# A change to a kernel

A Trainium2 kernel in Tile for eight cores. Each change is traced through the code before it is run; then its result is given, and at the end why.

## The inputs

From the reference program:

~~~python
D_MODEL = 1024
BATCH = 1
SEQ = 256
DEPTH = 1
CHUNK = 64
Q_BLOCK = 128
POOL_WINDOWS = (2, 4, 8, 16)
N_POOL_GROUPS = len(POOL_WINDOWS)
POOL_WIDTH = D_MODEL // 2
POOL_GROUP = POOL_WIDTH // N_POOL_GROUPS
N_HEADS = 4
HEAD_DIM = D_MODEL // 16
V_HEAD_DIM = 2 * HEAD_DIM
QK_WIDTH = N_HEADS * 2 * HEAD_DIM
ATTN_WIDTH = N_HEADS * V_HEAD_DIM
ROT_DIM = HEAD_DIM // 4
ROPE_THETA = 500000.0
N_BRANCHES = 2
IN_WIDTH = POOL_WIDTH + 2 * QK_WIDTH + ATTN_WIDTH + N_BRANCHES * D_MODEL
N_EXPERTS = 32
TOP_K = 4
D_EXPERT = D_MODEL
SWIGLU_LIMIT = 7.0
SWIGLU_ALPHA = 1.702
NORM_EPS = 1e-6
kernel_name = "hybrid_pool_diffattn_moe_block"
_drawn_inputs = setup_float32
def setup_float32(seed: int = 0) -> dict:
    key = jax.random.key(0)
    ks = jax.random.split(key, 26)
    f32 = jnp.float32
    nrm = lambda k, shape, sc: jax.random.normal(k, shape, f32) * sc
    L, D, E, F = DEPTH, D_MODEL, N_EXPERTS, D_EXPERT
    return {
        "x": nrm(ks[0], (BATCH, SEQ, D), 1.0),
        "mix_norm_g": 1.0 + nrm(ks[1], (L, D), 0.05),
        "w_in": nrm(ks[2], (L, D, IN_WIDTH), D ** -0.5),
        "b_branch_gate": nrm(ks[3], (L, N_BRANCHES * D), 0.02),
        "pool_w": nrm(ks[4], (L, N_POOL_GROUPS, POOL_GROUP, POOL_GROUP), POOL_GROUP ** -0.5),
        "pool_scale": 1.0 + nrm(ks[5], (L, POOL_WIDTH), 0.1),
        "pool_up": nrm(ks[6], (L, POOL_WIDTH, D), POOL_WIDTH ** -0.5),
        "q_norm_g": 1.0 + nrm(ks[7], (L, HEAD_DIM), 0.05),
        "k_norm_g": 1.0 + nrm(ks[8], (L, HEAD_DIM), 0.05),
        "lambda_q1": nrm(ks[9], (L, HEAD_DIM), 0.1),
        "lambda_k1": nrm(ks[10], (L, HEAD_DIM), 0.1),
        "lambda_q2": nrm(ks[11], (L, HEAD_DIM), 0.1),
        "lambda_k2": nrm(ks[12], (L, HEAD_DIM), 0.1),
        "subln_g": 1.0 + nrm(ks[13], (L, V_HEAD_DIM), 0.05),
        "attn_up": nrm(ks[14], (L, ATTN_WIDTH, D), ATTN_WIDTH ** -0.5),
        "w_out": nrm(ks[15], (L, D, D), D ** -0.5),
        "ffn_norm_g": 1.0 + nrm(ks[16], (L, D), 0.05),
        "router_w": nrm(ks[17], (L, D, E), D ** -0.5),
        "router_b": nrm(ks[18], (L, E), 0.01),
        "exp_w_gate": nrm(ks[19], (L, E, D, F), D ** -0.5),
        "exp_b_gate": nrm(ks[20], (L, E, F), 0.02),
        "exp_w_up": nrm(ks[21], (L, E, D, F), D ** -0.5),
        "exp_b_up": nrm(ks[22], (L, E, F), 0.02),
        "exp_w_down": nrm(ks[23], (L, E, F, D), F ** -0.5),
        "exp_b_down": nrm(ks[24], (L, E, D), 0.02),
    }
def setup_float32(seed=0):
    import zlib
    import numpy as np
    out = dict(_drawn_inputs(seed))
    spreads = {}
    factors = {'b_branch_gate': 3.16,
     'lambda_k1': 5.419,
     'exp_b_gate': 7.054,
     'exp_b_up': 8.0,
     'exp_b_down': 6.691}
    for name, (base, spread) in spreads.items():
        noise = np.random.default_rng([zlib.crc32(name.encode()), seed]).standard_normal(out[name].shape)
        drawn = base * np.exp(spread * noise) if base else spread * noise
        out[name] = __import__('jax').numpy.asarray(drawn.astype(out[name].dtype))
    for name, factor in factors.items():
        out[name] = (out[name] * factor).astype(out[name].dtype)
    return out
def setup_inputs():
    return {k: jnp.asarray(v).astype(jnp.bfloat16) for k, v in setup_float32(0).items()}
~~~

## The kernel

This version passes the check below. Parts that the changes do not touch are left out, as marked.

~~~python
import numpy as np
import ml_dtypes
import concourse.bass as bass
from concourse import mybir
from concourse.kernels.custom_comms.operand import get_peer_info
from concourse.libnrt import PhysicalAddress, logical_to_physical_core_id
BF = mybir.dt.bfloat16
F32 = mybir.dt.float32
ALU = mybir.AluOpType
ACTF = mybir.ActivationFunctionType
AX = mybir.AxisListType
ALL8 = ("core_a", "core_b", "hbm")
NE = 4
CAP = 64
ARMS = 512
THR = 64
EPS = 1e-6
DEPTH = 1 << 20
EARLY = 3 << 18
SHALLOW = ()
BLOCKS = ((0, 512), (512, 768), (768, 1024))
def input_shard_spec():
    return {
        "w_out": (None, ALL8[:2], None),
        "pool_up": (None, None, ALL8[:2]),
        "attn_up": (None, None, ALL8[:2]),
        "exp_w_gate": (None, ALL8, None, None),
        "exp_b_gate": (None, ALL8, None),
        "exp_w_up": (None, ALL8, None, None),
        "exp_b_up": (None, ALL8, None),
        "exp_w_down": (None, ALL8, None, None),
        "exp_b_down": (None, ALL8, None),
    }
def _tables():
    bf = ml_dtypes.bfloat16
    core = np.zeros((8, 128, 352), np.float32)
# ... lines 37 to 75 left out
    for j in range(4):
        msk[j, 384 + 32 * j:416 + 32 * j] = 1.0
    return core.astype(bf), com, msk.astype(bf)
def kernel(tc, ins, outs):
    nc = tc.nc
# ... lines 81 to 88 left out
    with ExitStack() as st:
        cp = st.enter_context(tc.sbuf_pool(name="const", bufs=1))
        rp = st.enter_context(tc.sbuf_pool(name="recv", bufs=1))
        wp = st.enter_context(tc.sbuf_pool(name="wts", bufs=1))
        pp = st.enter_context(tc.psum_pool(name="ps", bufs=1))
        def bank(i, shape, dt=F32, name="pb"):
            return pp.tile(shape, dt, name=f"{name}", tag=f"bank{i}")
        every = rp.tile([128, 8, 128], BF, name="every")
        big = rp.tile([128, 2048], BF, name="big")
        rs1 = rp.tile([128, 2, 1024], BF, name="rs1")
        H2 = rp.tile([128, 4, 2, 256], BF, name="H2")
        comb4 = rp.tile([128, 2, 4], F32, name="comb4")
# ... lines 101 to 104 left out
        rs2 += [rp.tile([128, 2, hi - lo], BF, name=f"rs2_{lo}")[:] for lo, hi in blocks[1:]]
        outg += [rp.tile([128, (hi - lo) // 128, 256], BF, name=f"outg_{lo}")[:] for lo, hi in blocks[1:]]
# ... lines 107 to 110 left out
        sems2 = [(cc.sems[5 + 2 * b], cc.sems[6 + 2 * b]) for b in range(len(blocks))]
        def send(sem, n, m, key, pieces):
            for arm in tc.SwitchCoreId([mybir.EngineType.Pool], n=ARMS):
                me = arm.logical % 8
                groups = {}
                for t in range(me - me % n, me - me % n + n):
                    to = PhysicalAddress.from_phys(
                        logical_to_physical_core_id(arm.logical - me + t, node_id_4=arm.node_id_4, trn_type="TRN2"),
                        node_id=arm.node_id_4)
                    reach = get_peer_info(arm.pa, to).peer_dma_mask if to != arm.pa else 0xFFFF
                    groups.setdefault((reach.bit_count(), key(t), reach), []).append(to)
                used, moves = 0, []
                for (_, k, reach), tos in sorted(groups.items(), key=lambda g: g[0]):
                    free = [e for e in range(16) if (reach & ~used) >> e & 1][:m]
                    assert len(free) == m
# ... lines 126 to 131 left out
        ones = cp.tile([128, 128], BF, name="ones")
        nc.vector.memset(ones[:], 1.0)
        half_c = cp.tile([128, 8], F32, name="half_c")
        nc.vector.memset(half_c[:], -0.5)
        epsc = cp.tile([128, 1], F32, name="epsc")
        nc.vector.memset(epsc[:], EPS)
        tl = cp.tile([128, 1], F32, name="tl")
        nc.scalar.activation(tl[:], epsc[:], ACTF.Sqrt)
        xt = cp.tile([128, 2, 1024], BF, name="xt", tag="A4", bufs=1)
        xr = ins["x"][0].rearrange("(h p) d -> p h d", p=128)
        nc.sync.dma_start(out=xt[:, 0, :], in_=xr[:, 0, :])
        comf = cp.tile([128, 144], F32, name="comf")
# ... lines 144 to 146 left out
        rows = cp.tile([28, 128], BF, name="rows")
# ... lines 148 to 150 left out
        rw = cp.tile([128, 4, 2, 32], BF, name="rw")
        nc.scalar.dma_start(out=rw[:].rearrange("p c j e -> p c (j e)"),
                          in_=ins["router_w"][0].rearrange("(c i j) e -> i c (j e)", c=4, j=2))
        rowg = cp.tile([3, 64], BF, name="rowg")
        rowb = cp.tile([8, 128], BF, name="rowb")
        nc.vector.memset(rowb[:], 0.0)
        ident = com[:, 0:128]
        onesf = cp.tile([128, 128], F32, name="onesf")
        nc.vector.memset(onesf[:], 1.0)
        ebias = cp.tile([128, 2, NE, 128], BF, name="ebias")
        bd = cp.tile([128, 1024], BF, name="bd")
# ... lines 162 to 164 left out
        wx = cp.tile([128, 8, 256], BF, name="wx", tag="q4", bufs=3)
        nc.sync.dma_start(out=wx[:], in_=w_in[:, :, bass.ds((pid % 4) * 512 + (pid // 4) * 256, 256)])
        core = cp.tile([128, 352], BF, name="core")
        nc.sync.dma_start(out=core[:], in_=t_core[bass.ds(pid, 1), :, :].rearrange("o p f -> p (o f)"))
        wg = cp.tile([128, 8, 256], BF, name="wg", tag="q4", bufs=3)
        nc.sync.dma_start(out=wg[:], in_=w_in[:, :, bass.ds((pid % 2) * 1024 + (pid // 2) * 256 + 2048, 256)])
        cf = comf[:, 96:144]
        msk = cp.tile([4, 512], BF, name="msk")
# ... lines 173 to 179 left out
        pw = cp.tile([128, 128], BF, name="pw")
        nc.sync.dma_start(out=pw[:], in_=ins["pool_w"][0, bass.ds(pid // 2, 1)].rearrange("o c d -> c (o d)"))
        up = cp.tile([128, 4, 256], BF, name="up")
# ... lines 183 to 187 left out
        wo = cp.tile([128, 2, 1024], BF, name="wo", tag="q4", bufs=3)
        nc.sync.dma_start(out=wo[:], in_=ins["w_out"][0].rearrange("(k p) d -> p k d", p=128))
        hG = [wp.tile([128, 1, 1024], BF, name=f"hG{i}", tag=f"hG{i}", bufs=1) for i in range(2)]
# ... lines 191 to 194 left out
        def load(key, shape, src):
            t = wp.tile(shape, BF, name="w_%s_%d_%d_%d" % key, tag="w", bufs=54)
            d = nc.sync.dma_start(out=t[:], in_=src)
            dmas.append((d.ins, shape[1] * shape[2] * 256))
            total = 0
            for prev, size in reversed(dmas):
                total += size
                if total > (EARLY if len(dmas) in SHALLOW else DEPTH):
                    tc.add_manual_dep(d.ins, prev.name, mybir.DependencyInfo(
                        mybir.DependencyClass.Sync, mybir.DependencyReason.DATA), reason="weight queue depth")
                    break
            wtiles[key] = t
        for e in range(NE):
# ... lines 208 to 212 left out
            if e < NE - 1:
                for q in range(8):
                    load(("d", e, q, 0), [128, 1, 1024], src[:, q:q + 1, :])
            else:
                for b, (lo, hi) in enumerate(blocks):
                    cuts = range(0, 9, 1024 // (hi - lo))
                    for f0, f1 in zip(cuts, cuts[1:]):
                        key = ("d", e, f0, 1000 + lo)
                        load(key, [128, f1 - f0, hi - lo], src[:, f0:f1, lo:hi])
                        for f in range(f0, f1):
                            wlast[lo, f] = wtiles[key][:, f - f0, :]
        def wdown(e, f, lo):
            if e < NE - 1:
                return wtiles["d", e, f, 0][:, 0, :], 0
            return wlast[lo, f], lo
        def after(d, e):
            tc.add_manual_dep(d.ins, e.ins.name, mybir.DependencyInfo(
                mybir.DependencyClass.NoSync, mybir.DependencyReason.DATA), reason="order")
            return d
        def after_h(d):
            return after(d, hd)
        def warm(n, d, b=7):
            pd = bank(b, [128, 256], name="pd")
            for _ in range(n):
                last = nc.tensor.matmul(pd[:], ones[:], core[:, 0:256], start=True, stop=True)
                if d is not None:
                    after(last, d)
            return last
        pd0 = bank(7, [128, 128], name="pd0")
        for _ in range(22):
            nc.tensor.matmul(pd0[:], ones[:], ones[:], start=True, stop=True)
        junk = cp.tile([128, 1024], BF, name="junk")
        ss1 = cp.tile([128, 2], F32, name="ss1")
        r1 = cp.tile([128, 2], F32, name="r1")
        def rsqrt_of(dst, ss, n, scale):
            nc.vector.tensor_scalar(dst, ss, scale, EPS, ALU.mult, ALU.add)
            return nc.gpsimd.tensor_tensor(dst, dst, half_c[0:dst.shape[0], 0:n], ALU.pow)
        colsT = cp.tile([128, 11], F32, name="colsT")
        gm1 = cp.tile([128, 8], F32, name="gm1")
        pc = bank(6, [128, 28], BF, name="pc")
        nc.tensor.transpose(pc[:], rows[:], ident[0:28, 0:28])
        nc.vector.tensor_scalar(gm1[:], pc[:, 0:8], -1.0, None, ALU.add)
        half_f = cp.tile([128, 8], F32, name="half_f")
        nc.vector.tensor_copy(half_f[:, 0:2], core[:, 256:258])
        nc.vector.tensor_copy(half_f[:, 2:8], core[:, 269:275])
        hT = [cp.tile([128, 2, 256], BF, name=f"hT{i}", tag=f"hx{i}", bufs=1) for i in range(4)]
        for a in range(8):
# ... lines 260 to 262 left out
            hd = nc.vector.tensor_copy(hT[a // 2][:, a % 2, :], pt[:])
            hs = nc.scalar.activation(hG[a // 2][:, a % 2, :], pt[:], ACTF.Copy, scale=gm1[:, a:a + 1])
        s3 = cp.tile([3, 128], BF, name="s3")
        nc.vector.tensor_copy(s3[:], core[0:3, 275:276].to_broadcast([3, 128]))
# ... lines 267 to 271 left out
        cm = cp.tile([128, 2, 24], F32, name="cm")
        cf16 = cf[:, 0:32].rearrange("p (h k) -> p h k", h=2)
        nc.vector.tensor_scalar(cm[:, :, 0:8], cf16[:, :, 0:8], half_f[:, 2:3], half_f[:, 3:4], ALU.mult, ALU.add)
        nc.vector.tensor_scalar(cm[:, :, 8:16], cf16[:, :, 8:16], half_f[:, 2:3], None, ALU.mult)
        nc.vector.tensor_scalar(cm[:, :, 16:24], cf[:, 32:48].rearrange("p (h k) -> p h k", h=2), half_f[:, 2:3],
                                None, ALU.mult)
        G = cp.tile([128, 2, 4, 64], F32, name="G", tag="t2", bufs=5)
        SN = cp.tile([128, 2, 4, 16], F32, name="SN")
# ... lines 280 to 288 left out
        for h in range(2):
            after(nc.scalar.activation(junk[:], xt[:, h, :], ACTF.Square, accum_out=ss1[:, h:h + 1]), hs)
        nc.scalar.activation(r1[:], ss1[:], ACTF.Sqrt, bias=epsc[:], scale=1.0 / 1024)
        pow1 = nc.vector.reciprocal(r1[:], r1[:])
        r1q = cp.tile([128, 2], F32, name="r1q")
        nc.vector.tensor_tensor(r1q[:], r1[:], r1[:], ALU.mult)
        nc.vector.tensor_scalar(r1q[:], r1q[:], 1.0 / 64, None, ALU.mult)
        diag = cp.tile([128, 2, 128], F32, name="diag", tag="diag", bufs=1)
        for h in range(2):
            nc.vector.tensor_scalar(diag[:, h, :], ident, r1[:, h:h + 1], None, ALU.mult)
        r1x = cp.tile([128, 2, 2], F32, name="r1x")
# ... lines 300 to 308 left out
        isel = cp.tile([128, 2, 128], BF, name="isel")
        for h in range(2):
            nc.vector.tensor_scalar(isel[:, h, :], ident, half_f[:, h:h + 1], None, ALU.mult)
        uind = cp.tile([4, 128], BF, name="uind")
        after_h(nc.vector.tensor_scalar(uind[:], msk[:, 0:128], half_f[0:4, 7:8], None, ALU.mult))
        qT = cp.tile([128, 2, 128], BF, name="qT")
        nc.vector.memset(qT[:], 0.0)
        sq = cp.tile([128, 8, 64], F32, name="sq", tag="t2", bufs=5)
        qk4 = prj[:].rearrange("p h (j d) -> p (h j) d", d=64)
        nc.scalar.activation(sq[:], qk4, ACTF.Square)
        ssq = cp.tile([128, 8], F32, name="ssq")
        qn = cp.tile([128, 8, 64], F32, name="qn", tag="t2", bufs=5)
        qr = cp.tile([128, 2, 2, 2, 64], BF, name="qr", tag="qr", bufs=1)
        rt = cp.tile([128, 8, 16], F32, name="rt")
# ... lines 323 to 325 left out
        for h in range(2):
            nc.vector.tensor_scalar(ssq[:, 4 * h:4 * h + 4], ssq[:, 4 * h:4 * h + 4], r1q[:, h:h + 1], EPS, ALU.mult, ALU.add)
        nc.scalar.activation(ssq[:], ssq[:], ACTF.Sqrt)
        nc.vector.reciprocal(ssq[:], ssq[:])
        nc.vector.tensor_tensor(rt[:, :, 0:8], qk4[:, :, 8:16], S8[:, :, 0:8], ALU.mult)
        nc.vector.tensor_tensor(rt[:, :, 8:16], qk4[:, :, 0:8], S8[:, :, 8:16], ALU.mult)
        nc.vector.tensor_tensor(qn[:], qk4, G8, ALU.mult)
        nc.vector.tensor_tensor(qn[:, :, 0:16], qn[:, :, 0:16], rt[:], ALU.add)
        for h in range(2):
            nc.vector.tensor_scalar(ssq[:, 4 * h:4 * h + 4], ssq[:, 4 * h:4 * h + 4], r1x[:, h, 0:1], r1x[:, h, 1:2],
                                    ALU.mult, ALU.add)
        qnj = qn[:].rearrange("p (h j m) d -> p j h m d", h=2, j=2)
        ssj = ssq[:].rearrange("p (h j m) -> p j h m", h=2, j=2)
        for j in range(2):
            sv = nc.vector.tensor_tensor(qr[:, j], qnj[:, j],
                                         ssj[:, j].unsqueeze(3).to_broadcast([128, 2, 2, 64]), ALU.mult)
        send(S_Q, 4, 8, lambda t: t % 4 // 2, lambda me, k: [(qr[:, k].rearrange("p h m d -> p (h m d)"),
                                                       rcv[:, me % 4].rearrange("p h d -> p (h d)"))])
        colsB = cp.tile([128, 8], F32, name="colsB")
# ... lines 345 to 347 left out
        lp = cp.tile([64, 2], F32, name="lp")
# ... lines 349 to 351 left out
        s0 = cp.tile([8, 128], BF, name="s0")
# ... lines 353 to 355 left out
        gsub = cp.tile([128, 128], F32, name="gsub")
        after(nc.scalar.mul(gsub[:], pgs[:], 0.8), sv)
        cnt_i = cp.tile([128, 192], mybir.dt.int32, name="cnt_i", tag="ex0", bufs=1)
        after(nc.gpsimd.iota(cnt_i[:, 0:128], pattern=[[1, 128]], base=0, channel_multiplier=-1), last_row)
        nc.gpsimd.iota(cnt_i[:, 128:192], pattern=[[1, 64]], base=1, channel_multiplier=0)
        Lst = cp.tile([128, 128], BF, name="Lst")
        after(nc.vector.tensor_scalar(Lst[:], cnt_i[:, 0:128], 0.0, None, ALU.is_gt), sv)
        count = cp.tile([128, 64], F32, name="count")
        after(nc.vector.tensor_copy(count[:], cnt_i[:, 128:192]), sv)
        iota = count[:]
        if THR < CAP:
            first = cp.tile([128, 64], F32, name="first")
# ... lines 368 to 370 left out
        le = cp.tile([128, 2], F32, name="le")
        after(nc.scalar.activation(le[:], pls[:], ACTF.Exp), sv)
        lam = cp.tile([128, 1], F32, name="lam")
        nc.vector.tensor_scalar(lam[:], le[:, 1:2], le[:, 0:1], -0.2, ALU.subtract, ALU.add)
        prb = bank(5, [128, 256], name="prb")
        nc.tensor.matmul(prb[:], onesf[:], diag[:].rearrange("p h t -> p (h t)"), start=True, stop=True)
        rB = cp.tile([128, 256], F32, name="rB", tag="rB", bufs=1)
# ... lines 378 to 387 left out
        kT = cp.tile([128, 256], BF, name="kT")
# ... lines 389 to 400 left out
        pT = cp.tile([128, 128], BF, name="pT")
# ... lines 402 to 404 left out
        mine = cp.tile([128, 2, 128], BF, name="mine")
        nc.scalar.activation(mine[:, 0, :], pyg[:], ACTF.Copy, scale=colsT[:, 10:11])
        mx = cp.tile([128, 2], F32, name="mx")
        nc.vector.reduce_max(mx[:], psc[:], AX.X)
        nmx = cp.tile([128, 2], F32, name="nmx")
        nc.vector.tensor_scalar(nmx[:], mx[:], -0.125, None, ALU.mult)
        ex = cp.tile([128, 2, 256], BF, name="ex", tag="t1", bufs=1)
        sm = cp.tile([128, 2], F32, name="sm")
        eT = cp.tile([128, 2, 256], BF, name="eT", tag="qr", bufs=1)
        po = bank(6, [128, 2, 128], name="po")
        for m in range(2):
            nc.scalar.activation(ex[:, m, :], psc[:, m, :], ACTF.Exp, bias=nmx[:, m:m + 1], scale=0.125,
                                 accum_out=sm[:, m:m + 1])
        for m in range(2):
# ... lines 419 to 426 left out
        rs = cp.tile([128, 2], F32, name="rs")
        nc.vector.reciprocal(rs[:], sm[:])
        nc.vector.tensor_tensor(rs[:, 1:2], rs[:, 1:2], lam[:], ALU.mult)
        o1 = cp.tile([128, 128], F32, name="o1")
        nc.vector.tensor_scalar(o1[:], po[:, 0, :], rs[:, 0:1], None, ALU.mult)
        nc.vector.scalar_tensor_tensor(o1[:], po[:, 1, :], rs[:, 1:2], o1[:], ALU.mult, ALU.add)
        so = cp.tile([128, 1], F32, name="so")
        nc.scalar.activation(junk[:, 0:128], o1[:], ACTF.Square, accum_out=so[:])
        rsqrt_of(so[:], so[:], 1, 1.0 / 128)
        ob = cp.tile([128, 128], BF, name="ob")
# ... lines 437 to 440 left out
        mo = nc.vector.tensor_copy(mine[:, 1, :], poT[:])
        send(S_O, 8, 4, lambda t: t % 2, lambda me, k: [(mine[:, k], every[:, me])])
        rb = cp.tile([1, 32], BF, name="rb")
        after(nc.gpsimd.dma_start(out=rb[:], in_=ins["router_b"][:, :]), pow1)
        g2r = cp.tile([4, 256], BF, name="g2r")
        after(nc.gpsimd.dma_start(out=g2r[:], in_=ins["ffn_norm_g"][0].rearrange("(c f) -> c f", c=4)), pow1)
        after(nc.gpsimd.dma_start(out=ebias[0:8, 0], in_=ins["exp_b_gate"][0].rearrange("e (a p) -> a e p", p=128)), pow1)
        after(nc.gpsimd.dma_start(out=ebias[0:8, 1], in_=ins["exp_b_up"][0].rearrange("e (a p) -> a e p", p=128)), pow1)
        after(nc.gpsimd.dma_start(out=bd[0:NE, :], in_=ins["exp_b_down"][0]), pow1)
        blk = cp.tile([128, 8, 64], BF, name="blk")
# ... lines 451 to 457 left out
        th = cp.tile([128, 2, 256], F32, name="th", tag="t2", bufs=5)
        after(nc.vector.tensor_tensor(th[:], pg[:], rB[:].unsqueeze(1).to_broadcast([128, 2, 256]), ALU.mult), sv)
        for s in range(2):
            nc.scalar.activation(th[:, s, :], th[:, s, :], ACTF.Tanh, bias=colsT[:, 8 + s:9 + s], scale=0.5)
        px2 = bank(0, [128, 256], name="px2")
        def own_rows(src, first):
            for q in range(4):
                for h in range(2):
                    lhs = core[:, 288 + 32 * h:320 + 32 * h] if first else com[:, 128 + 32 * h:160 + 32 * h]
                    d = nc.tensor.matmul(px2[32 * q:32 * q + 32, :], lhs, src[:, h, 256 * q:256 * q + 256],
                                         start=first and h == 0, stop=not first and h == 1, skip_group_check=True)
            return d
        pre = own_rows(xt, True)
        pg2 = bank(1, [128, 256], name="pg2")
        pre = after(nc.tensor.matmul(pg2[:], msk[:, 384:512], g2r[:], start=True, stop=True), pre)
        g2b = cp.tile([128, 256], F32, name="g2b", tag="diag", bufs=1)
        after(nc.scalar.copy(g2b[:], pg2[:]), mo)
        sumq = cp.tile([128, 4, 32], F32, name="sumq")
# ... lines 476 to 480 left out
        mT = cp.tile([128, 2, 256], BF, name="mT")
        for k in range(2):
            py = bank(3 - k, [128, 256], name=f"py{k}")
            for g in range(4):
                after(nc.tensor.matmul(py[:], up[:, g, 128 * k:128 * k + 128], ev[:, 256 * g:256 * g + 256],
                                       start=g == 0, stop=g == 3), pre)
            nc.vector.scalar_tensor_tensor(mT[:, k, :], th[:, k, :], 1.0, py[:], ALU.add, ALU.mult)
        part = cp.tile([128, 2, 1024], BF, name="part", tag="B4", bufs=1)
        pxs = [bank(4 + i, [128, 512], name=f"px{i}") for i in range(4)]
# ... lines 490 to 494 left out
        for i in range(4):
            h, n = divmod(i, 2)
            if n == 0:
                nc.vector.tensor_scalar(part[:, h, 512 * n:512 * n + 512], pxs[i][:], 0.5, None, ALU.mult)
            else:
                nc.scalar.mul(part[:, h, 512 * n:512 * n + 512], pxs[i][:], 0.5)
        cc.remote_dma_broadcast_einops(rs1[:], part[:], remote_sem=S_R1, rearrange="R (S p) h c -> S (R p) h c")
        cc.wait_inc(S_R1, 16, acquire=[rs1[:]])
        own_rows(rs1, False)
        s2 = cp.tile([128, 2], F32, name="s2")
        nc.scalar.activation(junk[:, 0:256], px2[:], ACTF.Square, accum_out=s2[:, 0:1])
        x2 = cp.tile([128, 256], F32, name="x2")
        nc.vector.tensor_copy(x2[:], px2[:])
        ps2 = bank(1, [128, 1], name="ps2")
        nc.tensor.matmul(ps2[:], sumq[:].rearrange("p j m -> p (j m)"), s2[:, 0:1], start=True, stop=True)
        xg = cp.tile([128, 256], F32, name="xg", tag="rB", bufs=1)
        nc.vector.tensor_scalar(s2[:, 1:2], ps2[:], 1.0 / 1024, EPS, ALU.mult, ALU.add)
        nc.gpsimd.tensor_tensor(s2[:, 1:2], s2[:, 1:2], half_c[:, 0:1], ALU.pow)
        nc.vector.tensor_tensor(xg[:], x2[:], g2b[:], ALU.mult)
        h2 = cp.tile([128, 256], BF, name="h2")
        nc.vector.tensor_scalar(h2[:], xg[:], s2[:, 1:2], None, ALU.mult)
        send(S_H, 8, 8, lambda t: 0, lambda me, k: [
            (h2[16 * g:16 * g + 16, :], H2[16 * me:16 * me + 16, g // 2, g % 2, :]) for g in range(8)])
        h2l = cp.tile([128, 256], BF, name="h2l")
# ... lines 519 to 522 left out
        h2T = cp.tile([128, 4, 128], BF, name="h2T", tag="t1", bufs=1)
# ... lines 524 to 531 left out
        lg = cp.tile([32, 32], F32, name="lg")
        nc.vector.tensor_copy(lg[:], pl[:])
        m8 = cp.tile([32, 8], F32, name="m8")
        nc.vector.max(m8[:], lg[:])
        i8 = cp.tile([32, 8], mybir.dt.uint32, name="i8")
        nc.vector.max_index(i8[:], m8[:], lg[:])
        i4 = cp.tile([32, 4], F32, name="i4")
        nc.vector.tensor_scalar(i4[:], i8[:, 0:4], 1.0, None, ALU.add)
        nm = cp.tile([32, 1], F32, name="nm")
        nc.vector.tensor_scalar(nm[:], m8[:, 0:1], -1.0, None, ALU.mult)
        e4 = cp.tile([32, 4], F32, name="e4")
        se = cp.tile([32, 1], F32, name="se")
        nc.scalar.activation(e4[:], m8[:, 0:4], ACTF.Exp, bias=nm[:], accum_out=se[:])
        nc.vector.reciprocal(se[:], se[:])
        oh = cp.tile([32, 4, 32], F32, name="oh")
        nc.vector.tensor_tensor(oh[:], count[0:32, 0:32].unsqueeze(1).to_broadcast([32, 4, 32]),
                                i4[:].unsqueeze(2).to_broadcast([32, 4, 32]), ALU.is_equal)
        nc.vector.tensor_tensor(oh[:], oh[:], e4[:].unsqueeze(2).to_broadcast([32, 4, 32]), ALU.mult)
        cb = cp.tile([32, 32], F32, name="cb")
        nc.vector.reduce_sum(cb[:], oh[:].rearrange("p k e -> p e k"), AX.X)
        nc.vector.tensor_scalar(cb[:], cb[:], se[:], None, ALU.mult)
        cc.remote_dma_broadcast_einops(comb4[:], cb[:], remote_sem=S_C, rearrange="R (h p) (S e) -> S (R p) h e",
                                       sizes={"p": 16, "e": 4})
        cc.wait_inc(S_H, 64, acquire=[H2[:]])
        cc.wait_inc(S_C, 16, acquire=[comb4[:]])
        sel = cp.tile([128, 2, 4], BF, name="sel")
        nc.vector.tensor_scalar(sel[:], comb4[:], 0.0, None, ALU.is_gt)
        ppos = bank(0, [128, 2, 4], name="ppos")
        nc.tensor.matmul(ppos[:, 0, :], Lst[:], sel[:, 0, :], start=True, stop=True)
        nc.tensor.matmul(ppos[:, 1, :], ones[:], sel[:, 0, :], start=True, stop=False)
        nc.tensor.matmul(ppos[:, 1, :], Lst[:], sel[:, 1, :], start=False, stop=True)
        pcnt = bank(3, [128, 4], name="pcnt")
        for h in range(2):
            mm = nc.tensor.matmul(pcnt[:], ones[:], sel[:, h, :], start=h == 0, stop=h == 1)
        mm = warm(3, mm)
        nover = cp.tile([128, 8], F32, name="nover")
        over = cp.tile([128, 4, 4], F32, name="over")
        for k in range(4):
            nc.vector.tensor_scalar(over[:, :, k], pcnt[:], float(THR + CAP * k), None, ALU.is_gt)
        nc.vector.reduce_sum(nover[:, 0:4], over[:], AX.X)
        nc.vector.reduce_sum(nover[:, 4:5], over[:].rearrange("p e k -> p (e k)"), AX.X)
        nover_i = cp.tile([128, 8], mybir.dt.int32, name="nover_i")
        nc.vector.tensor_copy(nover_i[:, 0:5], nover[:, 0:5])
        slot = cp.tile([128, 8], F32, name="slot")
        nc.vector.scalar_tensor_tensor(slot[:], ppos[:].rearrange("p h e -> p (h e)"), 1.0,
                                       sel[:].rearrange("p h e -> p (h e)"), ALU.add, ALU.mult)
        P = cp.tile([128, 2, 4 * CAP], BF, name="P")
        for e in range(NE):
            nc.vector.tensor_tensor(P[:, :, CAP * e:CAP * e + CAP], iota.unsqueeze(1).to_broadcast([128, 2, CAP]),
                                    slot[:].rearrange("p (h e) -> p h e", h=2)[:, :, e:e + 1].to_broadcast([128, 2, CAP]),
                                    ALU.is_equal)
        P8 = P[:].rearrange("p h (e s) -> p (h e) s", e=4)
        cw = cp.tile([128, 8], F32, name="cw")
        nc.vector.tensor_scalar(cw[:], comb4[:].rearrange("p h e -> p (h e)"), 0.5, None, ALU.mult)
        Pw = cp.tile([128, 2, 4 * CAP], BF, name="Pw")
        cpad = cp.tile([128, 2, 128], BF, name="cpad")
        nc.vector.memset(cpad[:], 0.0)
        XT = []
        def gather(e, mm=mm):
            px = bank(2 + e, [128, 8, CAP], name=f"pxt{e}")
            x_ = cp.tile([128, 8, CAP], BF, name=f"XT{e}", tag=f"hx{e}", bufs=1)
            for i in range(2):
                for a in range(4 * i, 4 * i + 4):
                    for h in range(2):
                        after(nc.tensor.matmul(px[:, a, :], H2[:, a // 2, h, 128 * (a % 2):128 * (a % 2) + 128],
                                               P[:, h, CAP * e:CAP * e + CAP], start=h == 0, stop=h == 1), mm)
                if i == 0:
                    nc.vector.tensor_copy(x_[:, 0:4, :], px[:, 0:4, :])
                else:
                    nc.scalar.copy(x_[:, 4:8, :], px[:, 4:8, :])
            XT.append(x_)
        gather(0)
        gather(1)
        halves = {}
        def half_up(e, j, fill=()):
            if e == 1 and j == 1:
                overflow()
            k = ("exp_w_gate", "exp_w_up")[j]
            ps = bank(j, [128, 512], name=f"pgu{e}_{j}")
            seq(nc.tensor.matmul(ps[:], ebias[:, j, e, :], blk[:].rearrange("p f s -> p (f s)"), start=True, stop=False,
                                 skip_group_check=True))
            fill = list(fill)
            for a in range(8):
                if fill:
                    fill.pop(0)()
                w = wtiles[k, e, a, 0][:, 0, :]
                for f in range(8):
                    seq(nc.tensor.matmul(ps[:, 64 * f:64 * f + 64], w[:, 128 * f:128 * f + 128], XT[e][:, a, :],
                                         start=False, stop=a == 7, skip_group_check=True))
            halves[j] = ps
            if j == 1:
                a_ = cp.tile([128, 8, CAP], BF, name="ae", tag="ae", bufs=2)
                swiglu(halves[0][:], ps[:], a_[:].rearrange("p f s -> p (f s)"), 128)
                halves[2] = a_
                return a_
        last_mm = None
        def seq(d):
            nonlocal last_mm
            if last_mm is not None:
                after(d, last_mm)
            last_mm = d
            return d
        def swiglu(pg_, pu_, dst, n):
            g = cp.tile([n, 512], F32, name="ge", tag="q4", bufs=3)
            nc.vector.tensor_scalar(g[:], pg_, 7.0, None, ALU.min)
            t = cp.tile([n, 512], F32, name="te", tag="q4", bufs=3)
            nc.scalar.activation(t[:], g[:], ACTF.Tanh, scale=0.851)
            u = cp.tile([n, 512], F32, name="ue", tag="q4", bufs=3)
            nc.vector.tensor_scalar(u[:], pu_, 7.0, -7.0, ALU.min, ALU.max)
            nc.vector.scalar_tensor_tensor(t[:], t[:], 1.0, g[:], ALU.add, ALU.mult)
            nc.vector.scalar_tensor_tensor(dst, u[:], 1.0, t[:], ALU.add, ALU.mult)
        part2 = [cp.tile([128, 2, hi - lo], BF, name=f"part2_{lo}", tag=("A4", "hx0", "hx1")[i], bufs=1) for i, (lo, hi) in enumerate(blocks)]
        fin = [cp.tile([128, 256], BF, name=f"fin_{lo}") for lo, hi in blocks]
        orr = out[0].rearrange("(h p) d -> p h d", p=128)
        def overflow():
            total = nc.values_load(nover_i[0:1, 4:5], min_val=0, max_val=16)
            with tc.If(total > 0):
                with tc.For_i(0, NE, 1) as e:
                    rest = cp.tile([128, 2], F32, name="rest")
                    nc.vector.tensor_scalar(rest[:], slot[:].rearrange("p (h e) -> p h e", h=2)[:, :, bass.ds(e, 1)]
                                            .rearrange("p h o -> p (h o)"), float(-THR), None, ALU.add)
                    we = cp.tile([128, 2], F32, name="we")
                    nc.vector.tensor_copy(we[:], cw[:].rearrange("p (h e) -> p h e", h=2)[:, :, bass.ds(e, 1)]
                                          .rearrange("p h o -> p (h o)"))
                    eb = [cp.tile([1, 1024], BF, name=f"eb{j}", tag="t2", bufs=5) for j in range(2)]
                    for j, k in enumerate(("exp_b_gate", "exp_b_up")):
                        nc.gpsimd.dma_start(out=eb[j][:], in_=ins[k][0, bass.ds(e, 1), :])
                    n_e = nc.values_load(nover_i[0:1, bass.ds(e, 1)], min_val=0, max_val=4)
                    with tc.For_i(0, n_e, 1):
                        Po = cp.tile([128, 2, CAP], BF, name="Po")
                        Pwo = cp.tile([128, 2, CAP], BF, name="Pwo")
                        for h in range(2):
                            nc.vector.tensor_scalar(Po[:, h, :], count[:], rest[:, h:h + 1], None, ALU.is_equal)
                            nc.vector.tensor_scalar(Pwo[:, h, :], Po[:, h, :], we[:, h:h + 1], None, ALU.mult)
                        nc.vector.tensor_scalar(rest[:], rest[:], float(-CAP), None, ALU.add)
                        pxo = bank(2, [128, 8, CAP], name="pxo")
                        for a in range(8):
                            for h in range(2):
                                nc.tensor.matmul(pxo[:, a, :], H2[:, a // 2, h, 128 * (a % 2):128 * (a % 2) + 128], Po[:, h, :],
                                                 start=h == 0, stop=h == 1)
                        XO = cp.tile([128, 8, CAP], BF, name="XO", tag="hx0", bufs=1)
                        nc.vector.tensor_copy(XO[:], pxo[:])
                        pto = bank(3, [128, 256], BF, name="pto")
                        for i in range(2):
                            for h in range(2):
                                nc.tensor.transpose(pto[64 * i:64 * i + 64, 128 * h:128 * h + 128], Pwo[:, h, :], ident)
                        PTo = cp.tile([128, 256], BF, name="PTo", tag="qr", bufs=1)
                        nc.vector.tensor_copy(PTo[:], pto[:])
                        def piece(k, q):
                            t = cp.tile([128, 2, 1024], BF, name="wo_piece", tag="A4" if q % 2 == 0 else "B4", bufs=1)
                            nc.gpsimd.dma_start(out=t[:], in_=ins[k][0, bass.ds(e, 1), 256 * q:256 * q + 256, :]
                                                .rearrange("o (a p) f -> p (o a) f", p=128))
                            return t
                        pgu = [bank(2 + j, [128, 512], name=f"pgo{j}") for j in range(2)]
                        for j, k in enumerate(("exp_w_gate", "exp_w_up")):
                            for n in range(2):
                                nc.tensor.matmul(pgu[j][64 * n:64 * n + 64, :], ones[0:1, 0:64],
                                                 eb[j][:, 512 * n:512 * n + 512], start=True, stop=False, skip_group_check=True)
                            for q in range(4):
                                w = piece(k, q)
                                for i in range(2):
                                    for n in range(2):
                                        nc.tensor.matmul(pgu[j][64 * n:64 * n + 64, :], XO[:, 2 * q + i, :],
                                                         w[:, i, 512 * n:512 * n + 512],
                                                         start=False, stop=q == 3 and i == 1, skip_group_check=True)
                        as_ = cp.tile([128, 512], BF, name="as_", tag="t2", bufs=5)
                        swiglu(pgu[0][:], pgu[1][:], as_[:], 128)
                        pao = [bank(2 + n, [128, 4, CAP], BF, name=f"pao{n}") for n in range(2)]
                        for f in range(8):
                            r = 64 * (f // 4)
                            nc.tensor.transpose(pao[f // 4][:, f % 4, :], as_[r:r + 64, 128 * (f % 4):128 * (f % 4) + 128],
                                                ident[r:r + 64, r:r + 64])
                        ao = cp.tile([128, 8, CAP], BF, name="ao", tag="ae", bufs=2)
# ... lines 705 to 707 left out
                        for q in range(4):
                            w = piece("exp_w_down", q)
                            for n in range(2):
                                for i in range(2):
                                    nc.tensor.matmul(yo_[64 * n:64 * n + 64, :], ao[:, 2 * q + i, :],
                                                     w[:, i, 512 * n:512 * n + 512], start=q == 0 and i == 0,
                                                     stop=q == 3 and i == 1, skip_group_check=True)
                        yo = cp.tile([128, 512], BF, name="yo", tag="t2", bufs=5)
                        nc.vector.tensor_copy(yo[:], yo_[:])
                        for n in range(2):
                            for h in range(2):
                                nc.tensor.matmul(acc[h][n][:], PTo[64 * n:64 * n + 64, 128 * h:128 * h + 128],
                                                 yo[64 * n:64 * n + 64, :], start=False, stop=False,
                                                 skip_group_check=True)
        flip = [0]
        def evac(dst, src):
            flip[0] ^= 1
            if flip[0]:
                nc.vector.tensor_copy(dst, src)
            else:
                nc.scalar.copy(dst, src)
        def tables():
            gather(2)
            gather(3)
            nc.vector.tensor_tensor(Pw[:].rearrange("p h (e s) -> p (h e) s", e=4), P8,
                                    cw[:].unsqueeze(2).to_broadcast([128, 8, CAP]), ALU.mult)
            nc.vector.tensor_copy(cpad[:, :, 0:4], comb4[:])
            pwt = [bank(6 + i, [128, 2, 256], BF, name=f"pwt{i}") for i in range(2)]
            pct = bank(2, [128, 256], BF, name="pct")
            for e in (0, 2, 3):
                for i in range(2):
                    es = i if e == 0 else e
                    for h in range(2):
                        nc.tensor.transpose(pwt[e // 2][64 * i:64 * i + 64, e % 2, 128 * h:128 * h + 128],
                                            Pw[:, h, CAP * es:CAP * es + CAP], ident)
            for h in range(2):
                nc.tensor.transpose(pct[:, 128 * h:128 * h + 128], cpad[:, h, :], ident)
            PwT = cp.tile([128, 4, 256], BF, name="PwT")
            for i in range(2):
                nc.vector.tensor_copy(PwT[:, 2 * i:2 * i + 1 + i, :], pwt[i][:, 0:1 + i])
            combT = cp.tile([128, 256], BF, name="combT")
            nc.scalar.copy(combT[:], pct[:])
            acc = [[bank(4 + 2 * h + n, [128, 512], name=f"acc{h}{n}") for n in range(2)] for h in range(2)]
            for h in range(2):
                for n in range(2):
                    nc.tensor.matmul(acc[h][n][:], combT[:, 128 * h:128 * h + 128], bd[:, 512 * n:512 * n + 512],
                                     start=True, stop=False, skip_group_check=True)
            return PwT, acc
        def down_one(e, acts, between=None):
            yb = [bank(2 + n, [128, 512], name=f"yb{e}{n}") for n in range(2)]
            y = cp.tile([128, 1024], BF, name="y", tag="t2", bufs=5)
            def chunk(n, q):
                lo, hi = 512 * n, 512 * n + 512
                for i in range(2):
                    if e == 1:
                        w = wdown(i, q, lo)[0]
                        seq(nc.tensor.matmul(yb[n][64 * i:64 * i + 64, :], acts[i][:, q, :], w[:, lo:hi],
                                             start=q == 0, stop=q == 7, skip_group_check=True))
                        continue
                    w, off = wdown(e, 2 * q + i, lo)
                    seq(nc.tensor.matmul(yb[n][64 * i:64 * i + 64, :], acts[0][:, 2 * q + i, :], w[:, lo:hi],
                                         start=q == 0, stop=q == 3, skip_group_check=True))
            def done(n):
                evac(y[:, 512 * n:512 * n + 512], yb[n][:])
            nq = 8 if e == 1 else 4
            for q in range(nq):
                chunk(0, q)
            done(0)
            rest = [lambda q=q: chunk(1, q) for q in range(nq)] + [lambda: done(1)]
            if between is not None:
                between(rest)
            else:
                for r in rest:
                    r()
            def spread():
                for n in range(2):
                    for h in range(2):
                        seq(nc.tensor.matmul(acc[h][n][:], PwT[:, e if e > 1 else 0, 128 * h:128 * h + 128],
                                             y[:, 512 * n:512 * n + 512], start=False, stop=False, skip_group_check=True))
            return spread
        half_up(0, 0)
        act0 = half_up(0, 1)
        PwT, acc = tables()
        half_up(1, 0)
        act1 = half_up(1, 1)
        half_up(2, 0)
        spread = down_one(1, (act0, act1))
        act2 = half_up(2, 1)
        spread()
        half_up(3, 0)
        spread = down_one(2, (act2,), lambda rest: half_up(3, 1, [lambda: None, lambda: None] + rest))
        act = halves[2]
        spread()
        last_mm = warm(6, last_mm, 3)
        e = NE - 1
        y = cp.tile([128, 1024], BF, name="y", tag="t2", bufs=5)
        free = iter((0, 1, 2, 3))
        quarters = [[(c, bank(next(free), [128, 256], name=f"yl{c}")) for c in range(lo, hi, 256)] for lo, hi in blocks]
        prev = last_mm
        def order(d):
            nonlocal prev
            if prev is not None:
                after(d, prev)
            prev = d
        def down(b, q0, q1):
            lo = blocks[b][0]
            ds = []
            for q in range(q0, q1):
                for c, yq in quarters[b]:
                    for i in range(2):
                        w = wdown(e, 2 * q + i, lo)[0]
                        order(nc.tensor.matmul(yq[64 * i:64 * i + 64, :], act[:, 2 * q + i, :], w[:, c - lo:c - lo + 256],
                                               start=q == 0, stop=q == 3, skip_group_check=True))
        def scatter(b):
            lo, hi = blocks[b]
            n = lo // 512
            cols = slice(lo - 512 * n, hi - 512 * n)
            for j, (c, yq) in enumerate(quarters[b]):
                if j == 0:
                    nc.scalar.copy(y[:, c:c + 256], yq[:])
                else:
                    nc.vector.tensor_copy(y[:, c:c + 256], yq[:])
            for h in range(2):
                order(nc.tensor.matmul(acc[h][n][:, cols], PwT[:, e, 128 * h:128 * h + 128], y[:, lo:hi],
                                       start=False, stop=True, skip_group_check=True))
            nc.scalar.copy(part2[b][:, 0, :], acc[0][n][:, cols])
            nc.vector.tensor_copy(part2[b][:, 1, :], acc[1][n][:, cols])
            cc.remote_dma_broadcast_einops(rs2[b], part2[b][:], remote_sem=sems2[b][0],
                                           rearrange="R (S p) h c -> S (R p) h c")
        down(0, 0, 4)
        scatter(0)
        down(1, 0, 4)
        down(2, 0, 2)
        scatter(1)
        down(2, 2, 4)
        scatter(2)
        for b, (blo, bhi) in enumerate(blocks):
            s_r, s_o = sems2[b]
            cc.wait_inc(s_r, 16, acquire=[rs2[b]])
            q0, q1 = blo // 256, bhi // 256
            rows_ = slice(32 * q0, 32 * q1)
            pf = bank(b % 2, [128, 256], name=f"pf{b}")
            for q in range(q0, q1):
                for h in range(2):
                    sm_ = nc.tensor.matmul(pf[32 * q:32 * q + 32, :], com[:, 128 + 32 * h:160 + 32 * h],
                                     rs2[b][:, h, 256 * q - blo:256 * q - blo + 256], start=h == 0, stop=h == 1,
                                     skip_group_check=True)
                    after(sm_, prev)
            nc.vector.tensor_tensor(fin[b][rows_, :], pf[rows_, :], x2[rows_, :], ALU.add)
            cc.remote_dma_broadcast_einops(outg[b], fin[b][rows_, :], remote_sem=s_o, repeat="R (g p) c -> S (R p) g c", sizes={"p": 16})
            cc.wait_inc(s_o, 16, acquire=[outg[b]])
            for q in range(q0, q1):
                nc.sync.dma_start(out=orr[:, :, 256 * q:256 * q + 256], in_=outg[b][:, 2 * (q - q0):2 * (q - q0) + 2, :])
~~~

## The check

Each version is built for the chip and then run in the instruction-level simulator with its race detector on. The run must end, and the outputs must be finite and agree with the reference within bounds. A version can fail by a data race, a semaphore race, a deadlock, NaN or inf, wrong values, a read of memory that it has not written, or a refusal by the build. The simulator fills memory that was never written with NaN and refuses most reads of bytes that still belong to an earlier tile. Tile gives a tile its slot at its first write; tiles of one tag take their slots in the order in which the code first writes them, while other ready work may be reordered; a deadlock over slots is found when the kernel is built.

## Change 1, to the kernel above

~~~diff
--- before.py
+++ after.py
@@ -618,10 +618,19 @@
                 for f in range(8):
                     seq(nc.tensor.matmul(ps[:, 64 * f:64 * f + 64], w[:, 128 * f:128 * f + 128], XT[e][:, a, :],
                                          start=False, stop=a == 7, skip_group_check=True))
-            halves[j] = ps
-            if j == 1:
+            if j == 0:
+                g = cp.tile([128, 512], F32, name="ge", tag="q4", bufs=3)
+                nc.vector.tensor_scalar(g[:], ps[:], 7.0, None, ALU.min)
+                t = cp.tile([128, 512], F32, name="te", tag="q4", bufs=3)
+                nc.scalar.activation(t[:], g[:], ACTF.Tanh, scale=0.851)
+                nc.vector.scalar_tensor_tensor(t[:], t[:], 1.0, g[:], ALU.add, ALU.mult)
+                halves[0] = t
+            else:
                 a_ = cp.tile([128, 8, CAP], BF, name="ae", tag="ae", bufs=2)
-                swiglu(halves[0][:], ps[:], a_[:].rearrange("p f s -> p (f s)"), 128)
+                u = cp.tile([128, 512], F32, name="ue", tag="q4", bufs=3)
+                nc.vector.tensor_scalar(u[:], ps[:], 7.0, -7.0, ALU.min, ALU.max)
+                nc.vector.scalar_tensor_tensor(a_[:].rearrange("p f s -> p (f s)"), u[:], 1.0, halves[0][:],
+                                               ALU.add, ALU.mult)
                 halves[2] = a_
                 return a_
         last_mm = None
@@ -785,6 +794,10 @@
                         seq(nc.tensor.matmul(acc[h][n][:], PwT[:, e if e > 1 else 0, 128 * h:128 * h + 128],
                                              y[:, 512 * n:512 * n + 512], start=False, stop=False, skip_group_check=True))
             return spread
+        def skip():
+            pass
+        def both(fs):
+            return lambda: [f() for f in fs]
         half_up(0, 0)
         act0 = half_up(0, 1)
         PwT, acc = tables()
@@ -795,7 +808,7 @@
         act2 = half_up(2, 1)
         spread()
         half_up(3, 0)
-        spread = down_one(2, (act2,), lambda rest: half_up(3, 1, [lambda: None, lambda: None] + rest))
+        spread = down_one(2, (act2,), lambda rest: half_up(3, 1, [skip, skip, skip, both(rest[:2]), skip, skip, both(rest[2:4]), rest[4]]))
         act = halves[2]
         spread()
         last_mm = warm(6, last_mm, 3)
~~~

### Trace

1. The diff, hunk by hunk.
 - Hunk 1, `half_up`, j == 0: drops `halves[j] = ps`. It adds tiles `ge` and `te` ([128,512] F32, tag `q4`, bufs=3), a min, a Tanh and `(t+1)*g` in place, then `halves[0] = t`. PSUM bank 0 is read here.
 - Hunk 1, j == 1: drops the call of `swiglu`. It adds `ue` (tag `q4`), a min/max out of bank 1, and `(u+1)*halves[0]` into `a_` (tag `ae`, bufs=2).
 - Hunk 2: adds `skip` and `both`, which touch no memory.
 - Hunk 3: the fill list handed to `half_up(3, 1, ...)` changes. The pieces of `down_one(2)` (bank 3, `y`, the `seq` chain) move in issue order. No semaphore of a transfer is touched.

2. Arithmetic of hunk 1. The old order was g = min(pg,7), t = tanh(0.851g), u = clamp(pu), t = (t+1)g, dst = (u+1)t. The new code does the same five operations with the same dtypes, split over two calls. Does `halves[0]` hold the right expert? Calls run (0,0),(0,1),(1,0),(1,1),(2,0),(2,1),(3,0),(3,1). Each j=1 call follows the j=0 call of its own expert, although `down_one(1)` comes between (2,0) and (2,1), and `down_one` never writes `halves`. The closing line is `halves[0] = t`.

3. Operand legality. `tensor_scalar(g[:], ps[:], ...)` has one PSUM input and an SBUF output. Tanh is SBUF to SBUF on ScalarE. The last `scalar_tensor_tensor` takes `u[:]` and `halves[0][:]`, both SBUF, both starting at partition 0, so the Trainium skill's VectorE rule about two SBUF inputs in different quadrants is not touched. Both are [128,512], and the output view of [128,8,64] is 512 wide. A `q4` slot is sized by `wx` at 8*256*2 = 4096 bytes; `ge` needs 2048, so no space is added.

4. PSUM lifetimes. Bank 0 of expert e was formerly held until `swiglu` in j=1; now its last reader is the `min` in j=0. The next writer of bank 0, `half_up(e+1, 0)`, makes a new tile of tag `bank0` and gets it only after that read. Does an early release let something into bank 0 during `overflow`? The printed overflow banks are 2 and 3, plus `acc` in 4 to 7; the allocation of `yo_` is left out. Any bank-0 tile would in any case be ordered by its tag after the `min`. VectorE reads bank 0 while TensorE fills bank 1: the Trainium skill's PSUM page puts the collision in the same bank and quadrant, so these are apart.

5. `q4` order on the main path: wx, wg, wo, g0, t0, u0, g1, t1, [overflow g, t, u], u1, g2, t2, u2, g3, t3, u3. For g0, t0, u0 the three weight tiles are finished, as before. g1 takes g0's slot, free after `(t0+1)*g0`. t1 needs one of t0 or u0, freed by the write of act0, which needs only bank 1 of expert 0. The same holds for g2/t2 after u1 and for g3/t3 after u2. No first write there waits on an instruction that depends on it.

6. `overflow` is called at the head of `half_up(1, 1)`, and now t1 is live across it, because its reader is the act1 write after the block. Inside, the unchanged `swiglu` writes `ge`, `te`, `ue` under the same tag. Live at entry: t1 only, since g1's last read, `(t1+1)*g1`, stands in code before the If. Two slots remain: go takes one, to takes the other. uo is written in code before `(to+1)*go`, so in code order four tiles are live in three slots. Does that lock?

7. The test: what does uo's slot wait for? A release of go, whose accessors are the min, the Tanh and `(t+1)*g`. None of them reads uo. The multiply needs only `to` after Tanh and `go`. Only first writes within a tag are held to code order; the multiply writes an already placed tile, so it counts as other ready work and may pass the blocked write. Then go is released, uo takes its slot, and `dst` reads uo and to. There is no cycle, only a changed VectorE order. The release lies inside the loop body, so the block needs nothing from outside. It would lock only if VectorE work were kept strictly in code order at slot assignment, which contradicts the stated reordering.

8. Next inner-loop trip: go, to and uo are all released by the end of the body, and t1 keeps a slot none of them was given. After the loop u1 takes a free slot. The default back edge carries an all-engine barrier, so trips do not overlap. If `total` is 0 the block is skipped and t1 is intact.

9. Tag `ae`, two slots: act0, overflow `ao`, act1, act2, act3. `a_` is first written only by the final multiply, after the overflow, so the order is as before. `ao` uses the second slot while act0 lives, then act1 takes it. act2 waits for act0 or act1, read to the end in `down_one(1)`, which precedes `half_up(2, 1)`. act3 takes the other; act2 may still be read by late chunks, in its own slot.

10. The fill list. For e=2, nq = 4, so `rest` has four chunks and one `done(1)`: five entries. The new list has eight: a = 0, 1, 2 skip; a = 3 runs chunks q=0 and 1; a = 4, 5 skip; a = 6 runs q=2 and 3; a = 7 runs `done(1)`. `rest[:2]`, `rest[2:4]` and `rest[4]` cover all five once, and the loop pops eight times. Each chunk entry captures its `q` by default argument. Chunk q=0 alone has `start=True` per 64-partition half of bank 3, q=3 has `stop`.

11. Is the accumulation in bank 1 disturbed by the pieces between its matmuls? They write bank 3, and `first_mm` clears only the bank it writes. All matmuls pass through `seq`. `done(1)` copies bank 3 to `y` after the four chunks are emitted, so its dependency includes them; `spread()` follows and reads both halves of `y`, `done(0)` having written the first. `flip` is still toggled in the order done(0), done(1), one after the other.

12. Weight slots: 3*24 + 16 + 8 = 96 tiles over 54, if the omitted loads make one tile per gate and up row, as the keys suggest. Expert 2's down tiles are now held until a = 3 and a = 6. By `half_up(3, 1)` the other 64 tiles of experts 0 to 2 are released, while the last load needs 42, so the later release blocks no needed load.

13. `halves[2] = a_` is still set before `act = halves[2]`; `skip` and `both` are defined before use; `swiglu` remains for the overflow.

14. Weighing: arithmetic, banks, fill order and the main-path slots close. The riskiest new access is the first write of `ue` in the overflow's `swiglu` while t1 holds a third slot. It is closed by `nc.vector.scalar_tensor_tensor(t[:], t[:], 1.0, g[:], ALU.add, ALU.mult)`, which needs no `ue` and frees `ge`. The forecast is a pass, with a slot deadlock at build as the remaining danger.

Verdict before the run: it passes the check (chance of passing: 76 in 100).

### Result

The version deadlocked.

~~~text
concourse.bass_interp.DeadlockException: Deadlock detected!
Tile ge_2924 (needed by I-2789, BassTileConditionalBlock from kernel.py::657) is waiting for a slot of tag 'q4' of pool 'const' (bufs=3); only 1 of that tag's slots is held (by te_2772), but this control-flow block can't start until as many are free as its body uses.
Tile w_d_3_0_1768_366 (needed by I-367, InstDMACopy from kernel.py::197) is waiting for a slot of tag 'w' of pool 'wts' (bufs=54); all of that tag's slots are held by w_d_0_0_0_210, w_d_0_1_0_212, w_d_0_2_0_214, w_d_0_3_0_216, w_d_0_4_0_218, w_d_0_5_0_220, w_d_0_6_0_222, w_d_0_7_0_224, w_d_1_0_0_258, w_d_1_1_0_260, w_d_1_2_0_262, w_d_1_3_0_264, w_d_1_4_0_266, w_d_1_5_0_268, w_d_1_6_0_270, w_d_1_7_0_272, w_d_2_0_0_306, w_d_2_1_0_308, w_d_2_2_0_310, w_d_2_3_0_312, w_d_2_4_0_314, w_d_2_5_0_316, w_d_2_6_0_318, w_d_2_7_0_320, w_d_3_0_1000_354, w_d_3_0_1512_362, w_d_3_2_1000_356, w_d_3_4_1000_358, w [cut]
If the tiles on a line above must be live at the same time, raise bufs= for their tag or give some of them another tag.
Core 0, ins I-369, InstDMACopy from kernel.py::197 deadlocked waiting for instruction I-367, InstDMACopy from kernel.py::197 to start in instruction I-369
Core 0, ins I-3044, InstTensorScalarPtr from kernel.py::631 deadlocked waiting for instruction I-2929, InstTensorScalarPtr from kernel.py::649 to start in instruction I-3044
Core 0, ins I-3045, InstTensorScalarPtr from kernel.py::632 deadlocked waiting for instruction I-3044, InstTensorScalarPtr from kernel.py::631 to complete in instruction I-3045
Core 0, ins I-3045, InstTensorScalarPtr from kernel.py::632 deadlocked waiting for instruction I-2943, InstTensorCopy from kernel.py::715 to start in instruction I-3045
Core 0, ins I-3113, InstTensorScalarPtr from kernel.py::623 deadlocked waiting for instruction I-3044, InstTensorScalarPtr from kernel.py::631 to start in instruction I-3113
[cut]
~~~

## Trying a fix

The message's first line says that the block at line 657 (I-2789) wants `q4` slots for `ge_2924` while `te_2772` holds one of three. Its body first writes `ge`, `te` and `ue` in `swiglu`: three slots, all required free before the block starts. `halves[0] = t`, set by the change, keeps expert 1's `te` live across `overflow()`, and its reader, the act1 write, stands after the block: 3 - 1 = 2. Step 7's reordering inside the body cannot help a block that never starts. The `w` line, cut in its list, follows: expert 0 to 2 down tiles await later matmuls. A repair must have no gate tile live at block entry. Moving the call to the head of `half_up(1, 0)` does so without more SBUF; `half_up` is its only caller.

~~~diff
--- before.py
+++ after.py
@@ -605,5 +605,5 @@
         halves = {}
         def half_up(e, j, fill=()):
-            if e == 1 and j == 1:
+            if e == 1 and j == 0:
                 overflow()
             k = ("exp_w_gate", "exp_w_up")[j]
~~~

At the new place `g0`, `t0` and `u0` end with the act0 write, so all three `q4` slots can be free, and `g1`, `t1`, `u1` follow the block. `tables()` has already made `acc`; tag `ae` holds only act0, leaving a slot for `ao`; XT0 has had its last read. Banks 0 and 1 are free after act0's reads, so the left-out `yo_` likely fits. The remaining risk is a later slot shortage from the delayed release of expert 2's down tiles. Chance of passing: 87 in 100.

The patched version passed the check.

The run confirms that the patch cures the fault for the check; the patched version was not run on a chip. The early gate arithmetic stays, but expert 1's gate matmuls no longer precede the block in code order. "A repair must have no gate tile live at block entry" is too strong: it may be live under another tag with a free slot. That `yo_` fits was a guess at left-out lines.

## Why change 1 failed

The deciding rule is in the message: a control-flow block "can't start until as many are free as its body uses". The demand is counted for the whole body at entry, so a release inside the body does not lower it. In the original kernel expert 0's `swiglu` call stood wholly before `overflow()` and expert 1's wholly after it, so no live tile held `q4` across the block.

On a chip. The build stops while the instructions are being ordered, so no program exists and nothing reaches a chip.

The trace in hindsight. Step 7 went wrong. It asked the right question, since step 6 had t1 live across the block and four tiles for three slots, but closed it with "Only first writes within a tag are held to code order; the multiply writes an already placed tile". That assumed the block's tiles are placed one by one with `ge` released midway. The printed code gave the count: three `tag="q4", bufs=3` tiles in `swiglu`, and a fourth whose reader follows `overflow()`. The block's whole demand should have been set against the free slots.

Step 6's "Two slots remain: go takes one, to takes the other" and step 8's "t1 keeps a slot none of them was given" fail with it, because the block is given no slot until three are free. Step 5's "No first write there waits on an instruction that depends on it" is false for u1: its clamp waits for the block, the block waits for t1's slot, and that slot is freed only after the product that reads u1. Step 12 looked only at whether later loads find slots in normal flow; the `w` line does not show its count to be wrong. Step 14 put the remaining danger in the right block, though the tile that waits is `ge`, at the block's start, and not `ue`; it closed the danger with step 7's argument. Its claim that the main-path slots close falls with step 5's sentence.

The patched version keeps the early gate arithmetic and issues the block before t1 is first written, so the main-path `q4` order of step 5 holds with the block between u0 and g1.

To carry over. When the life of a tile that the body does not use is stretched across an If or loop block, add it to the number of same-tag slots the block's body uses and compare with `bufs`: the block needs the slots that its own tiles do not already hold free before it starts, and no release inside it can help it start.
